# A change to a kernel

A Trainium2 kernel in raw Bass. Each change is traced through the code before it is run; then its result is given, and at the end why.

## The inputs

From the reference program:

~~~python
D_MODEL = 1024
BATCH = 1
SEQ = 128
DEPTH = 1
DEC_BATCH = 1
DEC_SEQ = 512
PAST_LEN = 128
GRID_W = 64
N_FOURIER_GROUPS = 4
FOURIER_GROUP_DIM = 128
D_FOURIER = N_FOURIER_GROUPS * FOURIER_GROUP_DIM
RWKV_HEAD_DIM = 64
D_RWKV = D_MODEL
N_RWKV_HEADS = D_RWKV // RWKV_HEAD_DIM
LORA_W = 64
LORA_A = 64
LORA_G = 128
N_DIR = 2
SHORT_CONV = 3
GN_EPS = 64e-5
N_EXPERTS = 16
CAPACITY_FACTOR = 2
D_EXPERT = 2048
LN_EPS = 1e-5
DEEPNORM_ALPHA = (2.0 * DEPTH) ** 0.25
DEEPNORM_BETA = (8.0 * DEPTH) ** -0.25
IN_WIDTHS = (D_FOURIER, 3 * D_RWKV, N_DIR * LORA_W, N_DIR * LORA_A, LORA_G, D_MODEL, D_MODEL)
D_IN = sum(IN_WIDTHS)
SPLIT_POINTS = tuple(sum(IN_WIDTHS[:i + 1]) for i in range(len(IN_WIDTHS) - 1))
kernel_name = "fnet_rwkv7_ec_moe_diffusion_step"
_drawn_inputs = setup_inputs
def setup_inputs(seed: int = 0) -> dict:
    key = jax.random.key(seed)
    ks = iter(jax.random.split(key, 40))
    nrm = lambda shape, s: jax.random.normal(next(ks), shape, jnp.float32) * s
    D, R, H, N, E, L = D_MODEL, D_RWKV, N_RWKV_HEADS, RWKV_HEAD_DIM, N_EXPERTS, DEPTH
    conv_center = jnp.zeros((SHORT_CONV, 1), jnp.float32).at[SHORT_CONV // 2].set(1.0)
    return {
        "x_prompt": nrm((BATCH, SEQ, D), 1.0),
        "x_sample": nrm((DEC_BATCH, DEC_SEQ, D), 1.0),
        "state_fwd": nrm((DEC_BATCH, L, H, N, N), 0.5),
        "state_bwd": nrm((DEC_BATCH, L, H, N, N), 0.5),
        "c": nrm((DEC_BATCH, D), 1.0),
        "c_ctx": nrm((D,), 1.0),
        "w_ada": nrm((L, D, 6 * D), 0.5 * D ** -0.5),
        "b_ada": nrm((L, 6 * D), 0.02),
        "w_in": nrm((L, D, D_IN), D ** -0.5),
        "conv_w": conv_center + nrm((L, SHORT_CONV, 3 * R), 0.2),
        "w_decay0": jax.random.uniform(next(ks), (L, N_DIR, R), jnp.float32, -6.0, -1.0),
        "w_decay_up": nrm((L, N_DIR, LORA_W, R), 0.1 * LORA_W ** -0.5),
        "a0": nrm((L, N_DIR, R), 0.1),
        "a_up": nrm((L, N_DIR, LORA_A, R), 0.1 * LORA_A ** -0.5),
        "g_up": nrm((L, LORA_G, R), LORA_G ** -0.5),
        "k_k": 0.85 + nrm((L, R), 0.05),
        "k_a": 1.0 + nrm((L, R), 0.05),
        "r_k": nrm((L, H, N), 0.1),
        "gn_g": 1.0 + nrm((L, R), 0.05),
        "gn_b": nrm((L, R), 0.02),
        "w_fo": nrm((L, D_FOURIER, D), D_FOURIER ** -0.5),
        "w_ro": nrm((L, R, D), R ** -0.5),
        "w_out": nrm((L, D, D), DEEPNORM_BETA * D ** -0.5),
        "ln1_g": 1.0 + nrm((L, D), 0.05),
        "ln1_b": nrm((L, D), 0.02),
        "w_router": nrm((L, D, E), D ** -0.5),
        "w_e1": nrm((L, E, D, D_EXPERT), D ** -0.5),
        "w_e3": nrm((L, E, D, D_EXPERT), D ** -0.5),
        "w_e2": nrm((L, E, D_EXPERT, D), DEEPNORM_BETA * D_EXPERT ** -0.5),
        "ln2_g": 1.0 + nrm((L, D), 0.05),
        "ln2_b": nrm((L, D), 0.02),
    }
def setup_inputs(seed=0):
    import zlib
    import numpy as np
    out = dict(_drawn_inputs(seed))
    spreads = {}
    factors = {'state_fwd': 8.0,
     'state_bwd': 8.0,
     'w_decay_up': 7.616,
     'gn_g': 27.6,
     'gn_b': 64.0,
     'ln1_b': 2.833,
     'ln2_b': 2.772}
    for name, (base, spread) in spreads.items():
        noise = np.random.default_rng([zlib.crc32(name.encode()), seed]).standard_normal(out[name].shape)
        drawn = base * np.exp(spread * noise) if base else spread * noise
        out[name] = __import__('jax').numpy.asarray(drawn.astype(out[name].dtype))
    for name, factor in factors.items():
        out[name] = (out[name] * factor).astype(out[name].dtype)
    return out
~~~

## The kernel

This version passes the check below. Parts that the changes do not touch are left out, as marked.

~~~python
from contextlib import ExitStack
import numpy as np
import concourse.bass as bass
from concourse import mybir
F32, F32R, BF16 = mybir.dt.float32, mybir.dt.float32r, mybir.dt.bfloat16
ALU = mybir.AluOpType
ACT = mybir.ActivationFunctionType
P = 128
DM = 1024
KD = DM // P
LAT, CTX = 512, 128
TOK = LAT + CTX
# ... lines 13 to 60 left out
def front_phase(nc, d, ident, x, lora):
# ... lines 62 to 75 left out
    with ExitStack() as ctx:
        sb = lambda n, s, dt=F32: ctx.enter_context(nc.sbuf_tensor(n, s, dt))
        sem = lambda n: ctx.enter_context(nc.semaphore(n))
# ... lines 79 to 125 left out
        def _(sp):
# ... lines 127 to 132 left out
            def store(c):
# ... lines 134 to 136 left out
                dst = d["rkv"][i, n] if c < T_GATE else d["gates"][i, n]
# ... lines 138 to 192 left out
        def _(v):
# ... lines 194 to 239 left out
            for c in range(T_ALL):
# ... lines 241 to 244 left out
                elif T_RKV <= c < T_GATE:
# ... lines 246 to 392 left out
def scan_phase(nc, d, ident, lora, spare, early):
# ... lines 394 to 404 left out
    (J_DEC0, J_DEC1, J_NORM, J_RATE0, J_RATE1, J_VT, J_ST, J_SCAN1, J_SUB1, J_KEYS1, J_NONE0, J_NONE1, J_NONE2, J_BONUS) = range(14)
    NSLOT = J_BONUS + 1
    TURNS = (J_KT0, J_BT0, J_KT1, J_BT1) = range(NSLOT, NSLOT + 4)
    N_BONUS, N_GATE = 5, 6
    JOBS = [n for n in range(NSLOT + 4) if n not in (J_SCAN1, J_SUB1, J_KEYS1, J_NONE0, J_NONE1, J_NONE2)]
    NJ = len(JOBS)
# ... lines 411 to 413 left out
    with ExitStack() as ctx:
        sb = lambda n, s, dt=F32: ctx.enter_context(nc.sbuf_tensor(n, s, dt))
        sem = lambda n: ctx.enter_context(nc.semaphore(n))
# ... lines 417 to 420 left out
        one = sb("one_sb", [P, 1])
        w_dec, w_rate, w_g = sb("w_dec", [P, P]), sb("w_rate", [P, P]), sb("w_g", [P, P])
        rkv, kk = sb("rkv_T", [P, 3, TOK]), sb("kk_T", [P, TOK])
        r, k, v_ = [rkv[:, n, :] for n in range(3)]
# ... lines 425 to 436 left out
        TT, M = [spare[:, n * NG * NPROB * P:(n + 1) * NG * NPROB * P].rearrange("p (g q n) -> p g q n", g=NG, q=NPROB)
                 for n in range(2)]
        T, Z, Mo, TD = [sb(n, [P, NG, NPROB, HD]) for n in ("T", "Z", "Mo", "TT_diag")]
        y, gT = sb("y_T", [P, TOK])[:, :], sb("output_gate", [P, TOK])
        Mq = M.rearrange("p g q n -> p g (q n)")[:, :, 0:3 * 2 * HD].rearrange("p g (e h n) -> p g e h n", e=3, h=2)
        state_in = [sb(f"state_in{n}", [P, P]) for n in range(2)]
        S = [[sb(f"S{m}{n}", [P, P]) for n in range(2)] for m in range(2)]
        Sctx, Sfirst, Xs = [[sb(f"{x}{n}", [P, P]) for n in range(2)] for x in ("Sctx", "Sfirst", "Xs")]
        state_out = sb("state_out", [P, 2, P])
        F = [ctx.enter_context(nc.psum_tensor(f"ps_scan{n}", [P, 1024], F32)) for n in range(4)]
        bank = lambda n: F[n // 2][:, n % 2 * 512:(n % 2 + 1) * 512]
        b_z, b_dt = (lambda b: bank(BANKS[b][0])), (lambda b: bank(BANKS[b][1]))
        b_pair = lambda p: bank((0, 2, 1, 3)[p % 4])
        b_m = lambda h: bank(4 + h)
        b_chain = lambda dr, c: bank((4 if c == CT else 2) + dr)
        wide_of = lambda t, b: t[:, GROUPS[b][0]:GROUPS[b][1], :, :]
        ps_of = lambda bk, b, n=NPROB: bk[:, 0:(GROUPS[b][1] - GROUPS[b][0]) * n * HD].rearrange("p (c q n) -> p c q n", q=n, n=HD)
        U = lambda dr, c: M[:, c, 2 * dr, :]
        Sp = lambda dr, c: Sfirst[dr][:, :] if c == latent(dr, 0) else M[:, c, 2 * dr + 1, :]
        wide = ((0, LAT), (LAT, TOK))
        s_const, s_masks, s_parps, s_clear = sem("s_scan_const"), sem("s_masks"), sem("s_par_ps"), sem("s_states_clear")
        s_early = sem("s_merge_early")
        s_rkv, s_wup, s_wg, s_stin = sem("s_rkv"), sem("s_w_up"), sem("s_w_g"), sem("s_state_in")
        s_turn, s_kk, s_pe_turn = sem("s_turn"), sem("s_kk"), sem("s_pe_turn")
        s_cur, s_job, s_free = sem("s_par_cur"), sem("s_front_mm"), sem("s_front_read")
        s_sig, s_sq, s_rt = sem("s_sigmoids"), sem("s_k_squared"), sem("s_norm_root")
        s_G, s_e, s_eu, s_kb, s_bon = (sem("s_G"), sem("s_exp"), sem("s_exp_used"), sem("s_kb"),
                                               sem("s_bonus_in"))
        s_front = sem("s_front_done")
        s_a, s_am, s_m, s_ms = sem("s_pair_mm"), sem("s_pair_sb"), sem("s_m_mm"), sem("s_m_sb")
        s_tt0, s_ti, s_mo, s_full = sem("s_tt_start"), sem("s_t_start"), sem("s_m_off"), sem("s_tt_full")
        s_z, s_zs, s_dtt, s_dt, s_tt, s_t = (sem("s_z_mm"), sem("s_z_sb"), sem("s_dtt_mm"), sem("s_dt_mm"), sem("s_tt"),
                                             sem("s_t"))
        s_sp, s_x, s_xs, s_u, s_us, s_sn, s_s = (sem("s_state_scaled"), sem("s_x_mm"), sem("s_x_sb"), sem("s_u_mm"),
                                                 sem("s_u_sb"), sem("s_state_mm"), sem("s_state_next"))
        s_y, s_ys, s_so, s_sos, s_sout = (sem("s_y_mm"), sem("s_y_sb"), sem("s_state_out_tr"), sem("s_state_out_sb"),
                                          sem("s_state_out"))
        s_mu, s_yc, s_ysq, s_g, s_gs, s_var, s_vare, s_std, s_yg, s_ygo = (
            sem("s_mean_mm"), sem("s_y_centred"), sem("s_y_sq"), sem("s_g_mm"), sem("s_g_sb"), sem("s_var_mm"),
            sem("s_var_eps"), sem("s_std"), sem("s_yg"), sem("s_yg_out"))
        block = ctx.enter_context(nc.Block())
        rows = [("w_decay0", 0, 16), ("a0", 16, 16), ("k_k", 32, 8), ("k_a", 40, 8), ("r_k", 48, 8), ("gn_g", 56, 8), ("gn_b", 64, 8)]
        par_rows = Z[:, 0, 0:2, :].rearrange("p q n -> p (q n)")
        stage = NRR[:, :, :, :].rearrange("p a b n -> p (a b n)")
        levels_f = stage[:, 0:2 * TOP * HD].rearrange("p (l e n) -> p l e n", e=2, l=TOP)
        causal_f = stage[:, 2 * LEVELS * P:2 * LEVELS * P + 4 * P].rearrange("p (e l n) -> p e l n", e=2, l=2)
        N_CONST = len(rows) + 3
        def tiles(eng, body):
            for i in range(KD):
                body(i, i % 2, i == 0, i == KD - 1)
        @block.sync
        def _(sp):
            for name, r0, n in rows:
                a = d[name]
                if name == "r_k":
                    src = a[0].rearrange("(j h) n -> j (h n)", h=2)
                elif len(a.shape) == 3:
                    src = a[0].rearrange("t (j p) -> (t j) p", p=P)
                else:
                    src = a.rearrange("a (j p) -> (a j) p", p=P)
                sp.dma_start(par_rows[r0:r0 + n, :], src).then_inc(s_const, 16)
            sp.dma_start(headones[:, :], d["headones"]).then_inc(s_const, 16)
            sp.dma_start(causal_f, d["causal"]).then_inc(s_const, 16)
            sp.dma_start(levels_f, d["levels"]).then_inc(s_const, 16)
# ... lines 501 to 515 stand in the diff
                                     src[0, 0].rearrange("h a b -> (h a) b")[bass.ds(i * P + h * HD, HD), :]).then_inc(s_stin, 16)
            def load_gate(i):
                sp.dma_start(w_g[:, :], d["g_up"][0][:, bass.ts(i, P)]).then_inc(s_wg, 16)
            def store_states(i):
                await_(s_sos, i + 1)
                for dr, dst in enumerate((d["new_state_fwd"], d["new_state_bwd"])):
                    for h in range(2):
                        sp.dma_start(dst[0, 0].rearrange("h a b -> (h a) b")[bass.ds(i * P + h * HD, HD), :],
                                     state_out[h * HD:(h + 1) * HD, dr, h * HD:(h + 1) * HD]).then_inc(s_sout, 16)
            def store_tile(i):
# ... lines 526 to 534 stand in the diff
            load_rkv(2)
            sp.dma_start(early[0][:, :, :], d["fT"]).then_inc(s_early, 16)
            sp.dma_start(early[1][:, :, :], d["w_fo"][0].rearrange("(k p) n -> p k n", p=P)[:, :, 0:P]).then_inc(s_early, 16)
            for i in range(1, KD - 2):
                store_states(i - 1)
                await_(s_g, i)
                load_gate(i)
                store_tile(i - 1)
                loads(i + 2)
                load_rkv(i + 2)
            store_states(KD - 3)
            await_(s_g, KD - 2)
            load_gate(KD - 2)
            store_tile(KD - 3)
            store_states(KD - 2)
            await_(s_g, KD - 1)
            load_gate(KD - 1)
            store_tile(KD - 2)
            store_states(KD - 1)
            store_tile(KD - 1)
            sp.wait_ge(s_sout, 64 * KD + 64)
            sp.wait_ge(s_ygo, 16 * KD + 16)
            sp.wait_ge(s_early, 32)
        @block.gpsimd
        def _(g_):
            for dr in range(2):
                g_.memset(state_in[dr][:, :], 0.0)
                g_.memset(Sctx[dr][:, :], 0.0)
            g_.memset(TT[:, :, :, :], 0.0)
            g_.memset(one[:, :], 1.0)
            g_.memset(eps[:, 0:1], KK_EPS)
            g_.memset(eps[:, 1:2], GN_EPS)
            g_.drain().then_inc(s_clear, 1)
            g_.wait_ge(s_masks, 1)
            def body(i, m, first, last):
                def tt_start(n):
                    g_.wait_ge(s_ms, i * NG + n + 1)
                    diag = TD[:, n, :, :].rearrange("p (e h) n -> p e h n", e=2)
                    g_.tensor_tensor(diag, diag, level0[:, :, :].unsqueeze(2).broadcast_to([P, 2, 2, HD]), ALU.mult)
                    g_.drain()
                    g_.tensor_tensor(TD[:, n, :, :], TD[:, n, :, :], eye[:, :].unsqueeze(1).broadcast_to([P, NPROB, HD]), ALU.add).then_inc(s_tt0, 1)
                def t_start(b):
                    for p in range(*GROUPS[b]):
                        g_.tensor_tensor(T[:, p, :, :].rearrange("p (e h) n -> p e h n", e=2), Mq[:, ORDER[p], 0:2, :, :],
                                         levels[:, 0, :, :].unsqueeze(2).broadcast_to([P, 2, 2, HD]), ALU.mult)
                    g_.drain()
                    flat = wide_of(T, b).rearrange("p c q n -> p (c q) n")
                    g_.tensor_tensor(flat, flat, eye[:, :].unsqueeze(1).broadcast_to([P, (GROUPS[b][1] - GROUPS[b][0]) * NPROB, HD]), ALU.add).then_inc(s_ti, 1)
                def m_off(n):
                    b, l = steps[n]
                    if l > 1:
                        g_.wait_ge(s_z, i * NS + n - NGR + 1)
                    for p in range(*GROUPS[b]):
                        ins = g_.tensor_tensor(Mo[:, p, :, :].rearrange("p (e h) n -> p e h n", e=2), Mq[:, ORDER[p], 0:2, :, :],
                                               levels[:, l, :, :].unsqueeze(2).broadcast_to([P, 2, 2, HD]), ALU.mult)
                    ins.then_inc(s_mo, 1)
                for b in range(NGR):
                    for n in range(*GROUPS[b]):
                        tt_start(n)
                    m_off(b)
                    t_start(b)
                for n in range(NGR, ND):
                    m_off(n)
            tiles(g_, body)
        @block.scalar
        def _(act):
            chunks = lambda t: t.rearrange("p (t n) -> p t n", t=NT)
            ps = F[3][:, 0:TOK]
            def front(n, i, m):
                c = cur[m]
                done = lambda j: act.wait_ge(s_job, NJ * i + JOBS.index(j) + 1)
# ... lines 606 to 615 left out
                if n == J_DEC0:
                    act.wait_ge(s_rkv, 16 * i + 16)
                    act.activation(e2[:, :], k, ACT.Square, scale=c[:, C_KK:C_KK + 1]).then_inc(s_sq, 1)
                if n == J_NORM:
                    done(n)
                    act.activation(e2[:, :], ps, ACT.Ln, bias=eps[:, 0:1]).then_inc(s_free, 1)
                    act.drain()
                    act.activation(e2[:, :], e2[:, :], ACT.Exp, scale=-0.5).then_inc(s_rt, 1)
                if n == J_VT:
                    done(n)
                    act.activation(Vt[m][:, :, :], chunks(ps), ACT.Copy).then_inc(s_free, 1)
                if n == J_ST:
                    done(n)
                    act.activation(S[m][0][:, :], ps[:, 0:P], ACT.Copy)
                    act.activation(S[m][1][:, :], ps[:, P:2 * P], ACT.Copy).then_inc(s_free, 1)
                if n in (J_KT0, J_BT0, J_KT1, J_BT1):
                    done(n)
                    dst = {J_KT0: Kt[m][0], J_BT0: Bt[m][0], J_KT1: Kt[m][1], J_BT1: Bt[m][1]}[n]
                    act.activation(dst[:, :, :], chunks(ps), ACT.Copy).then_inc(s_free, 1)
                for at, dr, which in ((J_VT, 0, (0, 1)), (J_ST, 0, (2,)), (J_KEYS1, 1, (0, 1)), (J_NONE1, 1, (2,))):
                    if n != at:
                        continue
                    if which[0] == 0:
                        act.wait_ge(s_G, 2 * i + dr + 1)
                        act.activation(eT[m][:, dr, 0, :], half[:, dr, :], ACT.Exp, scale=-DECAY)
                        act.activation(eT[m][:, dr, 1, :], half[:, dr, :], ACT.Exp, scale=-2 * DECAY)
                    exps = ((G, -DECAY), (sg[0], -DECAY), (G, DECAY)) if dr == 0 else ((sg[1], DECAY), (G, DECAY), (sg[1], -DECAY))
                    for q in which:
                        src, scale = exps[q]
                        e = 3 * dr + q
                        if e == 1:
                            act.wait_ge(s_kk, i + 1)
                        if e >= 2:
                            act.wait_ge(s_eu, 6 * i + e - 1)
                        act.activation((e1, e2)[e % 2][:, :], src[:, :], ACT.Exp, scale=scale).then_inc(s_e, 1)
            def norm(n, i):
                if n == 0:
                    act.wait_ge(s_yc, i + 1)
                    act.activation(e2[:, :], y, ACT.Square).then_inc(s_ysq, 1)
                if n == 1:
                    act.wait_ge(s_var, i + 1)
                    act.activation(e2[:, :], ps, ACT.Ln, bias=eps[:, 1:2], scale=1.0 / HD).then_inc(s_vare, 1)
                    act.drain()
                    act.activation(e2[:, :], e2[:, :], ACT.Exp, scale=-0.5).then_inc(s_std, 1)
                if n == 2:
                    act.wait_ge(s_g, i + 1)
                    act.activation(gT[:, :], ps, ACT.Copy).then_inc(s_gs, 1)
            def part(i, n, kind):
                for dr in range(2):
                    c = latent(dr, n) if n < CT else CT
                    if kind == "X":
                        act.wait_ge(s_x, i * 2 * NT + 2 * CHAIN.index(n) + dr + 1)
                        if CHAIN.index(n):
                            act.wait_ge(s_u, i * 2 * NT + 2 * CHAIN.index(n) - 1 + dr)
                        act.activation(Xs[dr][:, :], b_chain(dr, c)[:, 0:P], ACT.Copy).then_inc(s_xs, 1)
                    if kind == "U":
                        act.wait_ge(s_u, i * 2 * NT + 2 * CHAIN.index(n) + dr + 1)
                        act.activation(U(dr, c), b_chain(dr, c)[:, P:2 * P], ACT.Copy).then_inc(s_us, 1)
            def body(i, m, first, last):
                for n, g in enumerate(ORDER):
                    act.wait_ge(s_m, i * NG + n + 1)
                    for h in range(2):
                        act.activation(TD[:, n, h::2, :], b_m(h)[:, 3 * HD:5 * HD].rearrange("p (e n) -> p e n", e=2), ACT.Copy)
                        ins = act.activation(Mq[:, g, :, h, :], b_m(h)[:, 0:3 * HD].rearrange("p (e n) -> p e n", e=3), ACT.Copy)
# ... lines 680 to 685 stand in the diff
                        act.wait_ge(s_z, i * NS + NGR * rd + b + 1)
                        act.activation(wide_of(Z, b)[:, :, 0:nq, :], ps_of(b_z(b), b, nq), ACT.Copy).then_inc(s_zs, 1)
                    evict(0)
                    evict(1)
                    for b in range(NGR):
                        if b == 1:
                            evict(2)
                        if not last and PER_ROUND * rd + b < NSLOT:
                            front(PER_ROUND * rd + b, i + 1, 1 - m)
                        if rd == TOP - 1:
                            act.wait_ge(s_dtt, i * NS + NGR * rd + b + 1)
                            for dr, hs in enumerate(HALVES):
                                ins = act.activation(TT[hs, CHUNKS[b], 2 * dr:2 * dr + 2, HALVES[1 - dr]], ps_of(b_z(b), b, 2)[hs], ACT.Copy)
                            ins.then_inc(s_full, 1)
                if not last:
                    front(J_KT0, i + 1, 1 - m)
                for n in CHAIN:
                    part(i, n, "X")
                    part(i, n, "U")
                    if not last and n in TURN_AT:
                        front(TURN_AT[n], i + 1, 1 - m)
                act.wait_ge(s_ygo, 16 * i + 16)
                act.wait_ge(s_y, i + 1)
                act.activation(y, F[0][:, 0:TOK], ACT.Copy).then_inc(s_ys, 1)
# ... lines 710 to 716 stand in the diff
                norm(n, KD - 1)
        @block.tensor
        def _(pe):
            pe.wait_ge(s_const, 16 * N_CONST)
            pe.transpose(F[0][:, 0:72], par_rows[0:72, :], ident[0:72, 0:72]).then_inc(s_parps, 1)
            def front(n, i, m):
                if n not in JOBS:
                    return
                pe.wait_ge(s_free, NJ * i + JOBS.index(n) + 1)
                if n in (J_DEC0, J_DEC1, J_RATE0, J_RATE1):
                    w, x = (w_dec, lora[0]) if n in (J_DEC0, J_DEC1) else (w_rate, lora[1])
                    c0, c1 = wide[n in (J_DEC1, J_RATE1)]
                    pe.wait_ge(s_wup, 32 * i + 32)
                    for dr, rows in enumerate(HALVES):
                        last = pe.matmul(F[3][:, dr * 512:dr * 512 + c1 - c0], w[rows, :], x[rows, c0:c1], start=True, stop=True)
                if n == J_NORM:
                    pe.wait_ge(s_sq, i + 1)
                    for c0, c1 in wide:
                        last = pe.matmul(F[3][:, c0:c1], headones[:, :], e2[:, c0:c1], start=True, stop=True)
                if n == J_ST:
                    pe.wait_ge(s_stin, 64 * i + 64)
                    for dr in range(2):
                        last = pe.transpose(F[3][:, dr * P:(dr + 1) * P], state_in[dr][:, :], ident[:, :])
                if n in (J_VT, J_KT0, J_BT0, J_KT1, J_BT1):
                    src = {J_VT: v_, J_KT0: K[0], J_BT0: B[0], J_KT1: K[1], J_BT1: B[1]}[n]
                    if n == J_VT:
                        pe.wait_ge(s_rkv, 16 * i + 16)
                    else:
                        pe.wait_ge(s_kb, 2 * i + 1 + (n in (J_KT1, J_BT1)))
                    for t in range(NT):
                        last = pe.transpose(F[3][:, t * P:(t + 1) * P], src[:, t * P:(t + 1) * P], ident[:, :])
                if n == J_BONUS:
                    pe.wait_ge(s_bon, i + 1)
                    for c0, c1 in wide:
                        last = pe.matmul(F[3][:, c0:c1], headones[:, :], bonus[m][:, c0:c1], start=True, stop=True)
                last.then_inc(s_job, 1)
            def norm(n, i, fronts):
                if n == 0:
                    pe.wait_ge(s_free, NJ * fronts + 1)
                    pe.wait_ge(s_ys, i + 1)
                    for c0, c1 in wide:
                        last = pe.matmul(F[3][:, c0:c1], headones[:, :], y[:, c0:c1], start=True, stop=True)
                    last.then_inc(s_mu, 1)
                if n == 1:
                    pe.wait_ge(s_yc, i + 1)
                    pe.wait_ge(s_ysq, i + 1)
                    for c0, c1 in wide:
                        last = pe.matmul(F[3][:, c0:c1], headones[:, :], e2[:, c0:c1], start=True, stop=True)
                    last.then_inc(s_var, 1)
                if n == 2:
                    pe.wait_ge(s_vare, i + 1)
                    pe.wait_ge(s_wg, 16 * i + 16)
                    for c0, c1 in wide:
                        last = pe.matmul(F[3][:, c0:c1], w_g[:, :], lora[2][:, c0:c1], start=True, stop=True)
                    last.then_inc(s_g, 1)
            def pair_products(i, m, n):
                g = ORDER[n]
                for dr in range(2):
                    for h in range(2):
                        p = NPROB * n + 2 * dr + h
                        hs = slice(h * HD, (h + 1) * HD)
                        out = b_pair(p)
                        if p >= 4:
                            pe.wait_ge(s_am, i * NG * NPROB + p - 3)
# ... lines 781 to 828 left out
                        for h in range(2):
                            for dr, hs in enumerate(HALVES):
                                last = pe.matmul(ps_of(b_z(b), b, 2)[hs, c, h, :], T[hs, p, 2 * dr + h, :], Z[hs, p, h, :], start=True, stop=True)
                    else:
                        for q in range(NPROB):
                            for hs in HALVES:
                                last = pe.matmul(ps_of(b_z(b), b)[hs, c, q, :], T[hs, p, q, :], Z[hs, p, q, :], start=True, stop=True)
                last.then_inc(s_dtt, 1)
                if l < TOP:
                    for c, p in enumerate(range(*GROUPS[b])):
                        for q in range(NPROB):
                            for hs in HALVES:
                                last = pe.matmul(ps_of(b_dt(b), b)[hs, c, q, :], Z[hs, p, q, :], T[hs, p, q, :], start=True, stop=True)
                    last.then_inc(s_dt, 1)
            def fill(n):
                for _ in range(n):
                    pe.matmul(F[0][:, TOK:1024], causal[:, 0, 0, :], causal[:, 0, :, :], start=True, stop=True)
            def turn(n, i, m, last):
                if not last:
                    front(n, i + 1, 1 - m)
                elif n != J_KT0:
                    fill(3)
            def part(i, m, n, kind):
                at, k = i * 2 * NT + 2 * CHAIN.index(n), CHAIN.index(n) - 1
                for dr in range(2):
                    c = latent(dr, n) if n < CT else CT
                    p0 = NPROB * POS[c] + 2 * dr
                    X, Ups, Sps = [b_chain(dr, c)[:, a * P:(a + 1) * P] for a in range(3)]
                    if kind == "X":
                        if c != CT:
                            pe.wait_ge(s_sp, i * 2 * CT + 2 * n + dr + 1)
                        for h in range(2):
                            cs = slice(h * HD, (h + 1) * HD)
                            last = pe.matmul(X[:, cs], NRR[:, p0 + h, 0, :], Vt[m][:, c, cs], start=(c == CT or h == 0), stop=(c == CT),
                                             skip_group_check=True)
                        if c != CT:
                            last = pe.matmul(X, AR[m][dr][:, c, 0, :], Sp(dr, c), start=False, stop=True, skip_group_check=True)
                        last.then_inc(s_x, 1)
                    if kind == "U":
                        pe.wait_ge(s_xs, at + dr + 1)
                        for h in range(2):
                            cs = slice(h * HD, (h + 1) * HD)
                            last = pe.matmul(Ups[:, cs], TT[:, c, 2 * dr + h, :], Xs[dr][:, cs], start=True, stop=True)
                        last.then_inc(s_u, 1)
                    if kind == "S":
                        pe.wait_ge(s_us, at + dr + 1)
                        pe.matmul(Sps, Bt[m][dr][:, c, :], U(dr, c), start=True, stop=False)
                        pe.matmul(Sps, Kt[m][dr][:, c, :], Vt[m][:, c, :], start=False, stop=True).then_inc(s_sn, 1)
            def output(m, c):
                Y = F[0][:, c * P:(c + 1) * P]
                for dr in range(2):
                    for h in range(2):
                        p, cs = NPROB * POS[c] + 2 * dr + h, slice(h * HD, (h + 1) * HD)
                        pe.matmul(Y[cs, :], U(dr, c)[:, cs], NRR[:, p, 2, :], start=(dr == 0), stop=False, skip_group_check=True)
                        last = pe.matmul(Y[cs, :], Vt[m][:, c, cs], NRR[:, p, 1, :], start=False, stop=(c == CT and dr == 1),
                                         skip_group_check=True)
                if c != CT:
                    for dr in range(2):
                        last = pe.matmul(Y, Sp(dr, c), AR[m][dr][:, c, 1, :], start=False, stop=(dr == 1), skip_group_check=True)
                return last
            def body(i, m, first, last):
                pe.wait_ge(s_front, i + 1)
                if not first:
                    pe.wait_ge(s_sos, i)
                for n in range(NG):
# ... lines 894 to 899 stand in the diff
                    pe.wait_ge(s_gs, i)
                for rd in range(TOP):
                    z_step(i, NGR * rd)
                    z_step(i, NGR * rd + 1)
                    if rd == TOP - 1:
                        turn(J_KT0, i, m, last)
                    for b in range(NGR):
                        if b == 1:
                            z_step(i, NGR * rd + 2)
                        if not last and PER_ROUND * rd + b < NSLOT:
                            front(PER_ROUND * rd + b, i + 1, 1 - m)
                        if rd == TOP - 1 and b:
                            fill(2)
                        t_step(i, NGR * rd + b)
                fill(3)
                pe.wait_ge(s_full, i * NGR + NGR)
                part(i, m, CT, "X")
                part(i, m, 0, "X")
                fill(2)
                part(i, m, CT, "U")
                part(i, m, 0, "U")
                turn(TURN_AT[0], i, m, last)
                part(i, m, CT, "S")
                part(i, m, 0, "S")
                output(m, CT)
                fill(1)
                for n in (1, 2):
                    part(i, m, n, "X")
                    fill(2)
                    part(i, m, n, "U")
                    turn(TURN_AT[n], i, m, last)
                    part(i, m, n, "S")
                    if n == 1:
                        fill(3)
                output(m, 1)
                fill(2)
                part(i, m, 3, "X")
                output(m, 2)
                part(i, m, 3, "U")
                pe.wait_ge(s_us, i * 2 * NT + 2 * NT)
                output(m, 0)
                output(m, 3).then_inc(s_y, 1)
                pe.wait_ge(s_s, 2 * i + 2)
                for dr in range(2):
# ... lines 944 to 950 stand in the diff
                norm(n, KD - 1, KD)
        @block.vector
        def _(v):
            chunks = lambda t: t[:, :].rearrange("p (t n) -> p t n", t=NT)
            ps = F[3]
            v.wait_ge(s_parps, 1)
            v.tensor_copy(par[:, :, :], F[0][:, 0:72].rearrange("p (n j) -> p n j", j=KD))
            v.tensor_copy(levels[:, :, :, :], levels_f)
            for dr in range(2):
                v.tensor_copy(level0[:, dr, :], levels_f[:, 0, 1 - dr, :])
            v.tensor_tensor(eye[:, :], ident[:, 0:HD], ident[:, HD:P], ALU.add)
            v.tensor_copy(causal[:, :, 0:2, :], causal_f)
            v.tensor_copy(causal[:, :, 2, :], causal_f[:, :, 1, :])
            v.drain().then_inc(s_masks, 1)
            v.sem_inc(s_sout, 64)
            v.sem_inc(s_ygo, 16)
            v.sem_inc(s_free, 1)
            def decays(i, dr, half_):
                if half_ == 0:
                    v.wait_ge(s_sig, 4 * i + 2)
                    if dr == 1:
                        v.wait_ge(s_e, 6 * i + 3)
                    for c in range(NT):
                        v.tensor_tensor_scan(G[:, c * P:(c + 1) * P], one[:, :].broadcast_to([P, P]), sg[dr][:, c * P:(c + 1) * P], 0.0, ALU.mult, ALU.add)
                    v.drain()
                    v.tensor_scalar(half[:, dr, :], chunks(G)[:, :, P - 1], 0.5, None, ALU.mult)
                    v.drain()
                else:
                    v.tensor_tensor(chunks(G), chunks(G), half[:, dr, :].unsqueeze(2).broadcast_to([P, NT, P]), ALU.subtract)
                    v.drain()
                    v.tensor_tensor(sg[dr][:, :], G[:, :], sg[dr][:, :], ALU.subtract).then_inc(s_G, 1)
            def keys(i, m, dr):
                v.wait_ge(s_sig, 4 * i + 4)
                v.tensor_scalar(B[dr][:, :], rate[dr][:, :], -1.0, cur[m][:, C_KA:C_KA + 1], ALU.add, ALU.mult)
                v.tensor_tensor(rate[dr][:, :], kk[:, :], rate[dr][:, :], ALU.mult)
                v.drain()
                v.scalar_tensor_tensor(K[dr][:, :], B[dr][:, :], 1.0, k, ALU.add, ALU.mult)
                v.drain()
                if dr == 0:
                    v.tensor_copy(bonus[m][:, :], K[0][:, :])
                else:
                    v.tensor_tensor(bonus[m][:, :], bonus[m][:, :], K[1][:, :], ALU.add)
            def operands(i, m, dr, which):
                for n in which:
                    e = (e1, e2)[(3 * dr + n) % 2]
                    v.wait_ge(s_e, 6 * i + 3 * dr + n + 1)
                    if n == 0:
                        ins = v.tensor_tensor(AR[m][dr][:, :, 1, :], r.rearrange("p (t n) -> p t n", t=NT), chunks(e), ALU.mult)
                    elif n == 1:
                        ins = v.scalar_tensor_tensor(AR[m][dr][:, :, 0, :], chunks(kk), -1.0, chunks(e), ALU.mult, ALU.mult)
                    else:
                        v.tensor_tensor(K[dr][:, :], K[dr][:, :], e[:, :], ALU.mult)
                        ins = v.tensor_tensor(B[dr][:, :], rate[dr][:, :], e[:, :], ALU.mult)
                    ins.then_inc(s_eu, 1)
                if which[-1] == 2:
                    v.drain().then_inc(s_kb, 1)
            def front(n, i, m):
                if n == J_DEC0:
                    v.drain()
                    v.tensor_copy(cur[m][:, :], par[:, :, bass.ds(i, 1)].rearrange("p n a -> p (n a)")).then_inc(s_cur, 1)
                if n == J_DEC1:
                    decays(i, 0, 0)
                if n == J_NORM:
                    decays(i, 0, 1)
                if n == J_RATE0:
                    v.wait_ge(s_rkv, 16 * i + 16)
                    v.wait_ge(s_rt, i + 1)
                    v.scalar_tensor_tensor(kk[:, :], k, cur[m][:, C_KK:C_KK + 1], e2[:, :], ALU.mult, ALU.mult)
                    v.drain().then_inc(s_kk, 1)
                if n == J_RATE1:
                    keys(i, m, 0)
                if n == J_VT:
                    operands(i, m, 0, (0, 1))
                if n == J_ST:
                    operands(i, m, 0, (2,))
                if n == J_SCAN1:
                    decays(i, 1, 0)
                if n == J_SUB1:
                    decays(i, 1, 1)
                if n == J_KEYS1:
                    keys(i, m, 1)
                if n == J_NONE0:
                    operands(i, m, 1, (0, 1))
                if n == J_NONE1:
                    operands(i, m, 1, (2,))
                    v.scalar_tensor_tensor(bonus[m][:, :], bonus[m][:, :], cur[m][:, C_RK:C_RK + 1], r, ALU.mult, ALU.mult).then_inc(s_bon, 1)
                if n == J_BONUS:
                    v.wait_ge(s_job, NJ * i + JOBS.index(J_BONUS) + 1)
                    v.tensor_tensor(bonus[m][:, :], ps[:, 0:TOK], v_, ALU.mult).then_inc(s_free, 1)
                    v.drain().then_inc(s_front, 1)
# ... lines 1041 to 1069 left out
            def state(i, m, n):
                for dr in range(2):
                    c = latent(dr, n) if n < CT else CT
                    v.drain()
                    v.wait_ge(s_sn, i * 2 * CT + 2 * CHAIN.index(n) + dr + 1)
# ... lines 1075 to 1086 left out
            def body(i, m, first, last):
                for n in range(NG):
                    masks(i, n)
                    if not first:
# ... lines 1091 to 1093 left out
                for rd in range(TOP):
                    for b in range(NGR):
                        if not first and PER_ROUND * rd + b in (2, NSLOT):
                            norm(N_BONUS if rd == 0 else N_GATE, i - 1, 1 - m)
                        if not last and PER_ROUND * rd + b < NSLOT:
                            front(PER_ROUND * rd + b, i + 1, 1 - m)
# ... lines 1100 to 1112 left out
            for n in range(NSLOT):
                front(n, 0, 0)
# ... lines 1115 to 1117 left out
def merge_phase(nc, d, ident, x1, affT, posT, slot_consts, early):
# ... lines 1119 to 1121 left out
    with ExitStack() as ctx:
        sb = lambda n, s, dt=F32: ctx.enter_context(nc.sbuf_tensor(n, s, dt))
        sem = lambda n: ctx.enter_context(nc.semaphore(n))
# ... lines 1125 to 1429 left out
def expert_phase(nc, d, ident, affT, posT, spare, slot_consts, x_sum, ye_last, selT):
# ... lines 1431 to 1438 left out
    with ExitStack() as ctx:
        sb = lambda n, s, dt=F32: ctx.enter_context(nc.sbuf_tensor(n, s, dt))
        sem = lambda n: ctx.enter_context(nc.semaphore(n))
# ... lines 1442 to 1487 left out
        def _(sp):
# ... lines 1489 to 1501 left out
            def body(i, first, last):
                for p in range(ROUND):
                    if first and p in (4, 5):
                        continue
                    if not first or p >= NBUF:
# ... lines 1507 to 1524 left out
        def _(act):
# ... lines 1526 to 1546 left out
            def body(i, first, last):
                for s in range(4):
                    if s:
                        turned_h(i, s - 1)
                    elif not first:
                        turned_h(i - 1, 3)
                    sigmoid(i, s)
                    if s == 0 and not first:
# ... lines 1555 to 1561 left out
        def _(g_):
# ... lines 1563 to 1575 left out
            def body(i, first, last):
                if not first:
# ... lines 1578 to 1584 left out
        def _(pe):
# ... lines 1586 to 1666 left out
            def body(i, first, last):
                for s in range(4):
                    prev = (i, s - 1) if s else None if first else (i - 1, 3)
# ... lines 1670 to 1698 left out
        def _(v):
# ... lines 1700 to 1733 left out
            def body(i, first, last):
                for s in range(4):
# ... lines 1736 to 1750 left out
                    if s == 0 and not first:
# ... lines 1752 to 1768 left out
def combine_phase(nc, d, ident, x, ye, selT, lng, lnb):
    EPS = LN_EPS / (ALPHA * ALPHA)
    with ExitStack() as ctx:
        sb = lambda n, s, dt=F32: ctx.enter_context(nc.sbuf_tensor(n, s, dt))
        sem = lambda n: ctx.enter_context(nc.semaphore(n))
# ... lines 1774 to 1816 left out
def layer(nc, d):
    sb = lambda ctx, n, s: ctx.enter_context(nc.sbuf_tensor(n, s, F32))
    with ExitStack() as whole:
# ... lines 1820 to 1822 left out
        with ExitStack() as mixer:
# ... lines 1824 to 1828 left out
            with ExitStack() as lo:
                lora = [sb(lo, f"lora{n}", [P, TOK]) for n in range(3)]
                first = nc.free_semaphores[0]
                front_phase(nc, d, ident, x1, lora)
                nc.sync.sem_clear(range(first, nc.free_semaphores[0]))
# ... lines 1834 to 1841 left out
INPUTS = ["x_prompt", "x_sample", "state_fwd", "state_bwd", "c", "c_ctx", "w_ada", "b_ada", "w_in", "conv_w", "w_decay0",
          "w_decay_up", "a0", "a_up", "g_up", "k_k", "k_a", "r_k", "gn_g", "gn_b", "w_fo", "w_ro", "w_out", "ln1_g", "ln1_b",
# ... lines 1844 to 1846 left out
def kernel(**inputs):
# ... lines 1848 to 1860 left out
    d["rkv"] = nc.dram_tensor("rkv_scratch", (KD, 3, P, TOK), F32).ap()
# ... lines 1862 to 1867 left out
~~~

## The check

Each version is built for the chip and then run in the instruction-level simulator with its race detector on. The run must end, and the outputs must be finite and agree with the reference within bounds. A version can fail by a data race, a semaphore race, a deadlock, NaN or inf, wrong values, a read of memory that it has not written, or a refusal by the build. The simulator fills memory that was never written with NaN and refuses most reads of bytes that still belong to an earlier tile.

## Change 1, to the kernel above

~~~diff
--- before.py
+++ after.py
@@ -501,15 +501,15 @@
             def await_(signal, value):
                 sp.wait_ge(signal, value)
                 sp.sem_inc(s_turn, 1)
-            def load_rkv(i, first=False):
-                if not first:
-                    await_(s_front, i)
+            def load_rkv(i):
+                await_(s_front, i)
                 sp.dma_start(rkv[:, :, :], d["rkv"][bass.ds(i, 1), :, :, :].rearrange("a n p t -> p (a n) t")).then_inc(s_rkv, 16)
-            def loads(i, first=False):
-                if not first:
-                    await_(s_job, NJ * (i - 1) + JOBS.index(J_ST) + 1)
+            def loads(i):
+                await_(s_job, NJ * (i - 1) + JOBS.index(J_ST) + 1)
                 sp.dma_start(w_dec[:, :], d["w_decay_up"][0].rearrange("e r c -> (e r) c")[:, bass.ts(i, P)]).then_inc(s_wup, 16)
                 sp.dma_start(w_rate[:, :], d["a_up"][0].rearrange("e r c -> (e r) c")[:, bass.ts(i, P)]).then_inc(s_wup, 16)
+                load_states(i)
+            def load_states(i):
                 for dr, src in enumerate((d["state_fwd"], d["state_bwd"])):
                     for h in range(2):
                         sp.dma_start(state_in[dr][h * HD:(h + 1) * HD, h * HD:(h + 1) * HD],
@@ -526,9 +526,7 @@
                 await_(s_yg, i + 1)
                 sp.dma_start(d["yg"][:, bass.ds(i, 1), :].rearrange("p a n -> p (a n)"), y).then_inc(s_ygo, 16)
             sp.wait_ge(s_clear, 1)
-            load_rkv(0, True)
-            loads(0, True)
-            load_gate(0)
+            load_states(0)
             loads(1)
             load_rkv(1)
             loads(2)
@@ -680,6 +678,8 @@
                     ins.then_inc(s_ms, 1)
                     if not first:
                         norm(n, i - 1)
+                    elif n < len(TURNS):
+                        front(TURNS[n], 0, 0)
                 for rd in range(TOP):
                     nq = NPROB if rd < TOP - 1 else 2
                     def evict(b):
@@ -710,7 +710,11 @@
                 act.wait_ge(s_so, i + 1)
                 act.wait_ge(s_sout, 64 * i + 64)
                 act.activation(state_out[:, :, :], bank(5)[:, 0:2 * P].rearrange("p (e n) -> p e n", e=2), ACT.Copy).then_inc(s_sos, 1)
-            for n in range(NSLOT + len(TURNS)):
+            act.dma_start(w_dec[:, :], d["w_decay_up"][0].rearrange("e r c -> (e r) c")[:, 0:P]).then_inc(s_wup, 16)
+            act.dma_start(w_rate[:, :], d["a_up"][0].rearrange("e r c -> (e r) c")[:, 0:P]).then_inc(s_wup, 16)
+            act.dma_start(rkv[:, :, :], d["rkv"][0:1, :, :, :].rearrange("a n p t -> p (a n) t")).then_inc(s_rkv, 16)
+            act.dma_start(w_g[:, :], d["g_up"][0][:, 0:P]).then_inc(s_wg, 16)
+            for n in range(NSLOT):
                 front(n, 0, 0)
             tiles(act, body)
             for n in range(NG):
@@ -894,6 +898,8 @@
                     pair_products(i, m, n)
                     if not first:
                         norm(n, i - 1, i + 1)
+                    elif n < len(TURNS):
+                        front(TURNS[n], 0, 0)
                 pe.wait_ge(s_am, i * NG * NPROB + NG * NPROB)
                 pe.wait_ge(s_ms, i * NG + NG)
                 if not first:
@@ -944,7 +950,7 @@
                     last_ = pe.transpose(bank(5)[:, dr * P:(dr + 1) * P], Sctx[dr][:, :], ident[:, :])
                 last_.then_inc(s_so, 1)
             pe.wait_ge(s_masks, 1)
-            for n in range(NSLOT + len(TURNS)):
+            for n in range(NSLOT):
                 front(n, 0, 0)
             tiles(pe, body)
             for n in range(NG):
~~~

### Trace

1. Hunks in order.
   a. SP helpers: `load_rkv` and `loads` lose their `first` branch. `load_states` is split out of `loads` (s_stin, state_in).
   b. SP start: `load_rkv(0, True)`, `loads(0, True)` and `load_gate(0)` go, and `load_states(0)` stays after `sp.wait_ge(s_clear, 1)`.
   c. ACT body: on the first tile, `front(TURNS[n], 0, 0)` for n < 4 (F[3], Kt[0], Bt[0], s_job, s_free).
   d. ACT prologue: four DMAs fill w_dec, w_rate, rkv and w_g (s_wup, s_rkv, s_wg), and the front loop shrinks to NSLOT.
   e. PE body: the same four fronts after `pair_products`.
   f. PE prologue: the loop shrinks to NSLOT.

2. Semaphore totals for tile 0. s_wup gets 16+16 = 32 from ACT, and PE waits `32 * i + 32`. s_rkv gets 16, s_wg gets 16 (PE waits `16 * i + 16`), and s_stin gets 4 × 16 = 64 (PE waits 64). All match. Four removed SP loads have four ACT replacements. The removed first branches never called `await_`, so the s_turn count is unchanged.

3. Can increments from two queues meet one wait? SP's `loads(1)` first awaits s_job ≥ JOBS.index(J_ST)+1. JOBS is 0..6, 13, 14..17, so J_ST has index 6, the value is 7 and NJ = 12. PE raises s_job to 7 only after its four decay and rate jobs, each behind s_wup ≥ 32, so both ACT weight loads have landed and been read. `load_rkv(1)` awaits s_front ≥ 1, raised by Vector after it waited s_rkv ≥ 16. `load_gate(1)` awaits s_g ≥ 1, which PE raises after s_wg ≥ 16. Each second batch of increments therefore starts after the first full count. The Trainium skill's "DMA: Bandwidth & Descriptors" warns that a later DMA on a shared semaphore may fill an earlier count; these waits rule that out. The two w_up loads share one semaphore but are only awaited together, at 32.

4. Do the ACT loads need s_clear? That wait covers `g_.memset` of state_in, Sctx, TT, one and eps. None of these is w_dec, w_rate, rkv or w_g, which are separate `sb` allocations. state_in is still loaded by SP after the wait, so this question closes.

5. Is d["rkv"] complete when ACT reads it? It is stored in front_phase by SP. The closing waits there are left out. `nc.sync.sem_clear(range(first, ...))` follows front_phase, which makes sense only with its stores counted off. GpSimd's `memset(TT...)` on `spare` also starts this block with no wait. How the Block's end orders ACT after SP's final store waits is not printed. This is a residual doubt, not a finding.

6. Could that SP sem_clear wipe an early ACT increment? The range runs from the first free number before the phase to the first free number after it. For it to be non-empty, freed numbers must not return to the front of the list, so scan_phase takes numbers beyond the range. The cleared numbers are not s_wup, s_rkv or s_wg.

7. Legality of the ACT DMAs: DRAM to SBUF in F32, no cast and no transpose. The skill permits plain DMAs from ACT. `d["rkv"][0:1]` has shape [1,3,P,TOK] and rearranges to [P,3,TOK], equal to rkv. The weight slices are [128,128]. ACT's first compute use of k sits behind `act.wait_ge(s_rkv, 16 * i + 16)`.

8. PE prologue by hand. Vector's `v.sem_inc(s_free, 1)` gives 1. The jobs J_DEC0..J_ST and J_BONUS wait for s_free 1..8 and raise s_job to 8. Their reads raise s_free to 9, the last by Vector's J_BONUS, which then raises s_front to 1. PE body(0) passes `pe.wait_ge(s_front, i + 1)` with no turn done. Does s_front need the turns? No, it comes only from J_BONUS.

9. PE body(0), n=0: pair_products(0), then front(J_KT0) waits s_free ≥ 8+1 = 9, met, and s_kb ≥ 1, met. Five transposes write F[3], raising s_job to 9. n=1: front(J_BT0) waits s_free ≥ 10, from ACT's front(J_KT0). ACT gets there after s_m ≥ 1 and done() at s_job ≥ 9. n=2: s_free ≥ 11. n=3: s_free ≥ 12, and BT1 raises s_job to 12 and s_free to 13. At n=4 the test n < 4 fails. NG covers the five chunks, so all four turns are run.

10. Deadlock through s_m? ACT at step n waits s_m ≥ n+1 before its turn. PE's turn n needs ACT's turn n−1, hence s_m ≥ n. The matmul that raises s_m is in left-out lines, but after the loop PE waits `s_ms ≥ i * NG + NG` with nothing issued between, so s_m ≥ NG must come from within the pair_products calls. Even a lag of one step would leave s_m ≥ n after pair_products(n). GpSimd and Vector do not wait on turns here. Vector finishes its prologue of 14 slots plus bonus (NSLOT = 14) independently; s_kb ≥ 2 comes from operands in J_NONE1. No cycle appears.

11. Next use of the counters: tile 1's front(J_DEC0) on PE waits s_free ≥ 12·1+0+1 = 13, precisely the value after BT1. ACT's done() for it waits s_job ≥ 13. For tile 2, s_job and s_free rise by 12 again, with J_KT0 ahead of the chain and TURN_AT placing the other three turns in it as before. On the last tile the fronts are skipped by `not last`, and the final norm waits `NJ * fronts + 1` = 97 = 1 + 8·12. The middle trip i=3 has `first` false and takes norm as before.

12. PSUM: the turns write F[3], banks 6 and 7. Pair products use banks 0..3 and b_m uses 4 and 5. norm also uses F[3] but is the other branch of the `if`. Vector's bonus read of F[3] ended before s_free 9. ACT's reads of F[3] are fenced by s_free. No bank meets two engines unordered.

13. K, B lifetime. They must survive into the pair phase of tile 0, where the turns now read them. Tile 1's overwrites come in `keys(1, ...)`, behind s_sig ≥ 8. Sigmoids for tile 1 presumably follow done() of its jobs (those ACT lines are left out), whose s_job > 12 lies after BT1 in PE order. Could K or B alias a pair-phase buffer? Lines 425 to 436 are left out, so this cannot be settled. The printed T, Z, Mo and TD are their own allocations, and NRR is used as constant stage only before s_masks.

14. e1 and e2: ACT formerly waited on the turns before touching e2 for tile 1. It still runs BT1 (done at s_job 12, whose PE job waited s_kb ≥ 2) before the `rd` loop's front(J_DEC0, 1). norm does not touch e2 on tile 0. Vector's reads of tile 0 are therefore ordered before the Square.

15. Kt[0], Bt[0] are first read in part "S" on PE after `pe.wait_ge(s_us, ...)`. ACT raises s_us after its turn copies in its strict FIFO, and PE's tile 1 fronts have also waited s_free ≥ 13 before that. The read has a writer and an order.

16. Forecast: no certain fault. Remaining doubts are an unseen alias of K or B with a pair-phase buffer and the unseen end of front_phase before the ACT read of d["rkv"]. The riskiest new access is PE's transpose of K and B into F[3] inside the pair phase, closed by `pe.wait_ge(s_free, NJ * i + JOBS.index(n) + 1)`. The version is expected to pass.

Verdict before the run: it passes the check (chance of passing: 85 in 100).

### Result

The version failed with a data race.

~~~text
RaceCondition: Single-core race (core 0)
READ(one_sb) without proper synchronization with prior op WRITE(one_sb) which is Pool instruction #10, but this READ is only synchronized with Pool instructions through #4.
Prior Instruction I-3745 :  PL Memset out=[dt.float32@one_sb_set:[[1, 128], [1, 1]]] mode=Const constant=1065353216 
Current Instruction I-15025 : DVE TensorScalarPtr wait:S[s_sigmoids]>=2 out=[dt.float32@G_T_set:[[640, 128], [1, 128]]] in=[dt.float32@one_sb_set:[[1, 128], [0, 128]], 0, dt.float32@sg0_set:[[640, 128], [1, 128]]] op0=AluOpType.mult reverse0=False op1=AluOpType.add reverse1=False apply_transpose=False is_tensor_scalar_addr=False is_scalar_tensor_tensor=True is_tensor_tensor_scan=True negate_second_output=False 
~~~

## Trying a fix

Vector's scan in `decays` reads `one` with only `s_sigmoids >= 2` behind it, while GpSimd's `g_.memset(one[:, :], 1.0)` is Pool instruction #10; the read is ordered after Pool work only through #4. Before the change, `sp.wait_ge(s_clear, 1)` preceded SP's weight and rkv loads, so weight DMA, PE job, ACT sigmoid and scan inherited `s_clear`. The four `act.dma_start` lines replaced those loads without that wait. Step 4 checked only the DMA destinations. `eps` loses its order too: ACT reads it as bias in J_NORM. A repair must put `s_clear` before both reads. One ACT wait between its DMAs and `front(n, 0, 0)` does so and keeps the loads early; a Vector wait would leave `eps` open.

~~~diff
--- before.py
+++ after.py
@@ -715,4 +715,5 @@
             act.dma_start(rkv[:, :, :], d["rkv"][0:1, :, :, :].rearrange("a n p t -> p (a n) t")).then_inc(s_rkv, 16)
             act.dma_start(w_g[:, :], d["g_up"][0][:, 0:P]).then_inc(s_wg, 16)
+            act.wait_ge(s_clear, 1)
             for n in range(NSLOT):
                 front(n, 0, 0)
~~~

ACT now passes `s_clear` before any sigmoid, so the scan's wait on `s_sig` carries the memset of `one`, and ACT's own order covers `eps`. GpSimd drains and raises `s_clear` before it waits on anything, so no cycle arises, and no count changes. What remains is a second fault hidden behind the first: an unseen alias of K or B with a pair-phase buffer, now that the turns run there. That likely does not occur. Chance of passing: 85 in 100.

The patched version passed the check.

The pass confirms that ACT's wait closes the reported race; the patched version was not run on a chip. No message named `eps`; that it lost its order is read from the printed lines. The line that raises `s_sig` is left out, so that ACT raises it is not printed; the pass agrees with it. The cause's "a Vector wait would leave `eps` open" is false for one placed before `v.drain().then_inc(s_masks, 1)`: PE's `s_masks` wait would carry it to ACT. The four DMAs stay ahead of the wait. ACT's first Square gives up its freedom to overlap the memsets.

## Why change 1 failed

A semaphore wait also orders everything downstream of it, so moving a load away from that wait can remove order from bytes the load never touches. SP's old place behind `s_clear` protected GpSimd's constants only through the load's completion.

The Trainium skill's "Trainium Architecture — The Big Picture" says engines run in parallel and synchronize only through semaphores, so a chip is exposed too: were the memsets late, the scan would use stale bytes.

The trace in hindsight. Step 4 went wrong. It asked "Do the ACT loads need s_clear?" and listed `one` and `eps` among the memsets, but tested only the loads' destinations and closed on that, without asking who reads the other buffers.

The printed lines leave no other chain in time. Vector's start waits only for `s_parps`, which PE raises after `s_const`, from SP loads issued before SP's wait. PE's `J_ST` does inherit `s_clear` through `s_stin`, but the first scan, in `J_DEC1`, and `J_NORM` come earlier. `s_masks`, which PE awaits before its first job, comes from Vector and carried no memset either.

Step 2 balanced counts without asking what each removed edge carried. Step 6 inferred from `sem_clear` how semaphore numbers are reused, which the printed lines do not establish. Step 10 miscounted without consequence: `NSLOT = J_BONUS + 1` is 14 with the bonus included, not 14 slots plus the bonus. Step 16 called an ordered PE transpose the riskiest access and held "no certain fault". The doubts it kept, about `d["rkv"]` and aliases of K or B, brought no failure in the patched version's run.

To carry over. When a load moves to another queue or ahead of a wait, list everything that the waits it no longer follows had ordered, including constants the load never touches, and find for each reader of those bytes a remaining chain to the writer's semaphore.
